# A change to a kernel

A Trainium2 kernel in raw Bass. Each change is traced through the code before it is run; then its result is given, and at the end why.

## The inputs

From the reference program:

~~~python
D_MODEL = 1024
BATCH = 1
SEQ = 256
DEPTH = 2
PLE_DIM = 256
SC_WIDTH = 512
SC_CONV = 3
GLA_HEADS = 4
GLA_DK = 64
GLA_DV = 128
GLA_GATE_RANK = 16
GLA_TAU = 16.0
GLA_CHUNK = 64
MLA_HEADS = 4
MLA_NOPE = 128
MLA_ROPE = 64
MLA_V = 128
MLA_Q_RANK = 256
MLA_KV_RANK = 128
ROPE_THETA = 10000.0
Q_BLOCK = 128
N_GROUPS = 8
EXPERTS_PER_GROUP = 8
N_EXPERTS = N_GROUPS * EXPERTS_PER_GROUP
TOP_K = 2
EXPERT_HIDDEN = 256
MOE_BLOCK = 128
DN_ALPHA = (2 * DEPTH) ** 0.25
DN_BETA = (8 * DEPTH) ** -0.25
LN_EPS = 1e-5
RMS_EPS = 1e-6
GLA_QK = GLA_HEADS * GLA_DK
GLA_VW = GLA_HEADS * GLA_DV
MLA_QK = MLA_NOPE + MLA_ROPE
MLA_VW = MLA_HEADS * MLA_V
IN_SPLIT_SIZES = (SC_WIDTH, SC_WIDTH, SC_WIDTH,
                  GLA_QK, GLA_QK, GLA_VW, GLA_GATE_RANK, GLA_VW,
                  MLA_Q_RANK, MLA_KV_RANK, MLA_ROPE,
                  D_MODEL, D_MODEL, D_MODEL)
BR_WIDTH = SC_WIDTH + GLA_VW + MLA_VW
kernel_name = "hybrid_conv_gla_mla_hmoe_deepnorm"
~~~

The reference program's inputs, by name, type and shape:

~~~text
x: float32 [1, 256, 1024]
p: float32 [2, 1, 256, 256]
positions: int32 [1, 256]
ln0_g: float32 [1024]
ln0_b: float32 [1024]
w_in: float32 [2, 1024, 6608]
w_conv: float32 [2, 3, 512]
w_gla_gate: float32 [2, 16, 256]
b_gla_gate: float32 [2, 256]
gla_norm_g: float32 [2, 128]
mla_q_norm_g: float32 [2, 256]
mla_kv_norm_g: float32 [2, 128]
w_uq: float32 [2, 256, 768]
w_ukv: float32 [2, 128, 1024]
w_br: float32 [2, 1536, 1024]
w_o: float32 [2, 1024, 1024]
ln1_g: float32 [2, 1024]
ln1_b: float32 [2, 1024]
w_grp: float32 [2, 1024, 8]
b_grp: float32 [2, 8]
w_exp: float32 [2, 1024, 8, 8]
b_exp: float32 [2, 8, 8]
w_gate: float32 [2, 64, 1024, 256]
w_up: float32 [2, 64, 1024, 256]
w_down: float32 [2, 64, 256, 1024]
ln2_g: float32 [2, 1024]
ln2_b: float32 [2, 1024]
w_ple_gate: float32 [2, 1024, 1024]
b_ple_gate: float32 [2, 1024]
w_ple_up: float32 [2, 256, 1024]
ln3_g: float32 [2, 1024]
ln3_b: float32 [2, 1024]
~~~

## The kernel

This version passes the check below. Parts that the changes do not touch are left out, as marked.

~~~python
from contextlib import ExitStack
import numpy as np
import concourse.bass as bass
from concourse import mybir
F32 = mybir.dt.float32
I32 = mybir.dt.int32
U32 = mybir.dt.uint32
ALU = mybir.AluOpType
ACT = mybir.ActivationFunctionType
AX = mybir.AxisListType
D, SEQ, DEPTH, PLE = 1024, 256, 2, 256
T, K = SEQ // 128, D // 128
# ... lines 13 to 16 left out
ALPHA = float((2 * DEPTH) ** 0.25)
# ... lines 18 to 47 left out
JOBS += ["pu0", "pTr", "x2T0_hi", "pu1", "pg00", "x2T0_lo", "x2T1_hi", "pg10", "none", "x2T1_lo", "pg11", "none",
# ... lines 49 to 58 left out
TAIL = ["p", "pup", "pgw00", "pgw01", "pgw10", "pgw11", "bple", "ln2", "ln3"]
# ... lines 60 to 66 left out
def plan():
    order, last, landings, over_landings, layers = list(range(RING)), {}, {}, {}, []
    last[order[-1]], landings[order[-1]] = 0, 1
    for L in range(DEPTH):
# ... lines 71 to 94 left out
IDLE = {"first LayerNorm": 3, "first x": 1, "first xT": 1, "router": 0, "second LayerNorm": 6}
ROUND_LINKS, OVER_LINKS, TABLE_LINKS = 0, 0, 15
PAIRS = (MID - 2) // 2
def build(nc, a):
    ctx = ExitStack()
    with ctx:
        def sb(name, shape, dt=F32):
            return ctx.enter_context(nc.sbuf_tensor(name, shape, dt))
        def sem(name):
            return ctx.enter_context(nc.semaphore(name))
        ring = sb("ring", [128, RING, SLOT])
        x = sb("x", [128, T, D])
        xT = sb("xT", [128, K, SEQ])
# ... lines 108 to 121 left out
        wlr = mats[:, 0:128].rearrange("p (k n) -> p k n", k=K)
        gnorm = mats[:, 128:256]
        wr = mats[:, 256:832].rearrange("p (k n) -> p k n", k=K)
# ... lines 125 to 131 left out
        st6 = sb("st6", [128, T, 2, 6])
        mv = sb("mv", [128, T, 2])
        rstd = sb("rstd", [128, T])
        NS = 19592
        S = sb("scratch", [128, NS])
# ... lines 137 to 218 left out
        wr_bias = v2(oAc + 2 * NLG, K, NLG)
        x1T = [xT[:, :, 0:128], pads[:, 0:1024].rearrange("p (k n) -> p k n", k=K)]
# ... lines 221 to 232 left out
        xgT = pads[:, 0:1024].rearrange("p (k n) -> p k n", k=K)
        ysb = mats[:, 0:1024]
        silu = pads[:, 1024:1280]
        hperm = pads[:, 1280:1536].rearrange("p (c n) -> p c n", c=2)
        hT = pads[:, 1536:1792].rearrange("p (c n) -> p c n", c=2)
        PwT = pads[:, 1792:2048]
        Psel = [pads[:, 2048 + 256 * i:2304 + 256 * i].rearrange("p (t n) -> p t n", t=T) for i in range(2)]
        lg = pads[:, 1024:1168].rearrange("p (t n) -> p t n", t=T)
        rt = pads[:, 1168:1296].rearrange("p (t n) -> p t n", t=T)
        asg = pads[:, 1296:1424].rearrange("p (t n) -> p t n", t=T)
        alpha_ident = pads[:, 1424:1552]
        big = [pads[:, 1024 * i:1024 * i + 1024].rearrange("p (a b) -> p a b", a=OVER) for i in range(2)]
        oe = sb("oe", [128, OVER + 1], I32)
        idx = sb("idx", [128, 4, 8], U32)
        used[0] = slot0 + 2 * SLOT
        pT = v2(area(512), 2, SEQ)
        pus = v2(area(2048), 2, T, 512)
        pgs = v2(area(2048), 2, T, 512)
        ps = ctx.enter_context(nc.psum_tensor("ps", [128, 8, 512], F32))
        full = [sem(f"job_full{p}") for p in range(4)]
        free = [sem(f"job_free{p}") for p in range(4)]
        landed = [sem(f"landed{i}") for i in range(SLOTS)]
        over_landed = [sem(f"over_landed{i}") for i in range(SLOTS)]
        ring_free = sem("ring_free")
        x_ready = sem("x_ready")
        small = sem("small_loads")
        pre = [sem("first_x0"), sem("first_x1")]
        pre_pos, pre_vec = sem("first_positions"), sem("first_vec")
        x_begun = sem("x_begun")
        ln0_full, lnT_ready, xfinal = sem("ln0_full"), sem("lnT_ready"), sem("x_final")
        wgg_zero = sem("wgg_zero")
        inv_ready, pads_zero = sem("inv_ready"), sem("pads_zero")
        consts, ident_ready = sem("consts"), sem("ident_ready")
        dve_chain, act_chain = sem("dve_chain"), sem("act_chain")
        pool_chain = sem("pool_chain")
        ev = {n: sem(n) for n in (
            "lat_squares lat_normed kr_ready zabs_ready lnz_ready "
            "bcum_ready exps_ready gla_in_ready ktF_ready qr_ready "
            "ya_ready max0_ready exp0_ready "
            "soft0_ready max1_ready exp1_ready soft1_ready o_squares "
            "xp0_ready xp_ready xp_high_ready gmax_ready gexp_ready dtop_ready etop_ready asg0_ready asg_ready over_ready table_ready "
            "alpha_ready acc_begun router_sums_ready "
            "first_rv silu_ready_rs cs_ready ang_ready").split()}
        dve_steps = sem("dve_steps")
        for n in DVE_STEPS:
            ev[n] = dve_steps
        ws_ready, xs_ready = sem("weight_sums"), sem("x_sums")
        rv_full, rv_read = sem("rv_products"), sem("rv_products_read")
        cx_full, cx_read = sem("cx_products"), sem("cx_products_read")
        product_full, product_read = sem("product_full"), sem("product_read")
        branch_full, branch_read = sem("branch_products"), sem("branch_products_read")
        branch_ws, ys_ready = sem("branch_weight_sums"), sem("y_sums")
        sig_ready = sem("sig_ready")
        gate_summed, merged_ready = sem("gate_summed"), sem("merged_ready")
        sig_used, pgs_sig = sem("sig_used"), sem("ple_sigmoid")
        P_ready, gathered, xg_a, xg_d = sem("P_ready"), sem("gathered"), sem("xg_by_act"), sem("xg_by_dve")
        pwt_full, pwt_ready = sem("pwt_full"), sem("pwt_ready")
        h_full, silu_ready, h_ready = sem("h_full"), sem("silu_ready"), sem("h_ready")
        ht_full, ht_ready = sem("ht_full"), sem("ht_ready")
        y_low, y_full, y_ready, y_high = sem("y_low_full"), sem("y_full"), sem("y_ready"), sem("y_high")
# ... lines 293 to 298 stand in the diff
        first_rank, second_logits, first_P = sem("first_rank"), sem("second_logits"), sem("first_P")
        gathered_low = sem("gathered_low")
        weights_ready = sem("weights_ready")
        def bank(p, i=0):
            return 2 * (p % 4) + i
        def job(name):
            n = JOBS.index(name)
            return n % 4, len([j for j in JOBS[n % 4:n:4] if j != "none"])
        def pair(name):
            p = job(name)[0]
            return ps[:, 2 * p:2 * p + 2, :].rearrange("p a b -> p (a b)")
        def half(name, i):
            return ps[:, 2 * job(name)[0] + i, :]
        def wait_full(eng, name, L):
            p, i = job(name)
            eng.wait_ge(full[p], L * JOBS_OF[p] + (i + 1))
        def wait_free(eng, name, L):
            p, i = job(name)
            eng.wait_ge(free[p], L * JOBS_OF[p] + (i + 1))
        def wait_read(eng, name, L):
            p, i = job(name)
            eng.wait_ge(free[p], L * JOBS_OF[p] + (i + 2))
        def unit_pos(name):
            return UNITS.index(name) if name in UNITS else TAIL0 + TAIL.index(name)
        def slot_ap(i):
            if i < RING:
                return ring[:, i, :]
            if i == XSLOT:
                return x.rearrange("p t d -> p (t d)")
            o = slot0 + SLOT * (i - RING)
            return S[:, o:o + SLOT]
        def unit(name, L):
            return slot_ap(PLAN[L]["slots"][unit_pos(name)])
        def wait_unit(eng, name, L):
            q = unit_pos(name)
            eng.wait_ge(landed[PLAN[L]["slots"][q]], 16 * PLAN[L]["land"][q])
        def wait_ln3(eng, L):
            if L:
                wait_unit(eng, "ln3", L - 1)
            else:
                eng.wait_ge(landed[PLAN[0]["carried"]], 16)
        def once(eng, name, L):
            if name in DVE_STEPS:
                eng.wait_ge(dve_steps, len(DVE_STEPS) * L + DVE_STEPS.index(name) + 1)
            else:
                eng.wait_ge(ev[name], L + 1)
        def alone(eng):
            eng.sem_inc(passed, 1)
        class Chain:
            def __init__(self, eng, s):
                self.eng, self.s, self.base, self.c = eng, s, 0, 0
            def link(self, ins):
                self.c += 1
                ins.then_inc(self.s, 1)
                self.eng.wait_ge(self.s, self.base + self.c)
        def xT_turn(L, rnd, t):
            return 6 * L + 2 * rnd + t + 1
        def power(L, what, t=0):
# ... lines 357 to 360 left out
        def _(sp):
# ... lines 362 to 409 left out
            for L in range(DEPTH):
# ... lines 411 to 434 left out
                def load(q, n, experts, arrived, step=None, skipped=0):
# ... lines 436 to 444 left out
                    src = src.rearrange("e (p k) n -> p (e k n)", k=K) if n < 8 else \
# ... lines 446 to 499 left out
                for i, name in enumerate(TAIL):
# ... lines 501 to 508 left out
                    elif name.startswith("pgw"):
                        rows_unit(q, L, a["w_ple_gate"], 512 * int(name[4]), 4, 512 * int(name[3]), 512)
                    elif name == "bple":
# ... lines 512 to 520 left out
        def _(pool):
# ... lines 522 to 546 left out
            def rsqrt_of_norm(L, what, t, n):
                pool.wait_ge(power_in, n)
                rsqrt(rstd[:, t:t + 1], mv[:, t, 1:2], LN_EPS, power(L, what, t))
# ... lines 550 to 563 left out
            for L in range(DEPTH):
# ... lines 565 to 568 left out
                for i in range(3):
                    for t in range(T):
                        rsqrt_of_norm(L, f"ln{i + 1}", t, 6 * L + 2 * i + t + 3)
                    if i == 1 and L + 1 < DEPTH:
# ... lines 573 to 576 left out
        def _(pe):
            mm = pe.matmul
            def start_job(name, L):
                wait_free(pe, name, L)
            def end_job(name, ins):
                ins.then_inc(full[job(name)[0]], 1)
            def fm(name, units, L, nk=K, rhs=None, release=True):
                for un in units:
                    wait_unit(pe, un, L)
                start_job(name, L)
                per = nk // len(units)
                w = [unit(un, L).rearrange("p (k n) -> p k n", k=per) for un in units]
                out = pair(name)
                for m in range(4):
                    for k in range(nk):
                        ins = mm(out[:, m * SEQ:m * SEQ + SEQ], w[k // per][:, k % per, m * 128:m * 128 + 128],
# ... lines 593 to 598 left out
            def tm_tile(name, units, L, ncols, t):
                if t == 0:
                    for un in units:
                        wait_unit(pe, un, L)
                    start_job(name, L)
                w = [unit(un, L)[:, 0:4 * ncols].rearrange("p (k n) -> p k n", k=4) for un in units]
                for k in range(K):
                    ins = mm(half(name, t)[:, 0:ncols], xT[:, k, 128 * t:128 * t + 128], w[k // 4][:, k % 4, :],
                             start=(k == 0), stop=(k == K - 1))
# ... lines 608 to 622 left out
            def product(out, lhsT, rhs, more=False, signal=None):
                last = lhsT.shape[1] - 1
                for k in range(last + 1):
                    ins = mm(out, lhsT[:, k, :], rhs[:, k, :], start=(k == 0 and not more), stop=(k == last),
                             skip_group_check=True)
# ... lines 628 to 632 left out
            def quarters(name, L):
                return [unit(f"{name}{i}", L).rearrange("p (k n) -> p k n", k=4) for i in range(2)]
            def blocks(ap):
                return ap.rearrange("p (k n) -> p k n", k=4)
            def keep_clock(out, n):
                for _ in range(n):
                    mm(out, ident[:, :], ident[:, :].unsqueeze(1).to_broadcast([128, out.shape[1], 128]), start=True, stop=True)
            def transposes_of_x(prefix, rnd, L, t):
                for n, part in enumerate(("lo", "hi")):
                    name = f"{prefix}{t}_{part}"
                    start_job(name, L)
                    if n == 0:
                        pe.wait_ge(x_ready, xT_turn(L, rnd, t) + 1)
                    for kk in range(4):
                        k = 4 * n + kk
                        ins = pe.transpose(half(name, 0)[:, kk * 128:kk * 128 + 128],
                                           x[:, t, k * 128:k * 128 + 128], ident[:, :])
                        if kk == 0:
                            flush(ins)
                    end_job(name, ins)
# ... lines 653 to 655 left out
            def tm_quarter(name, unit_names, lhsT, L, t, n, between=None):
                start_job(name, L)
                for k in range(K):
                    un = unit_names[2 * n + k // 4]
                    if t == 0 and k % 4 == 0:
                        wait_unit(pe, un, L)
                    w = unit(un, L).rearrange("p (k n) -> p k n", k=4)
                    ins = mm(half(name, 0), lhsT[:, k, 128 * t:128 * t + 128], w[:, k % 4, :],
                             start=(k == 0), stop=(k == K - 1))
                    if k == 0:
                        flush(ins)
                    if between is not None and k in between:
                        between[k]()
                end_job(name, ins)
# ... lines 670 to 674 left out
            transposes_of_x("xT", 0, 0, 0)
            pe.wait_ge(lnT_ready, 1)
            keep_clock(ps[:, 7, :].rearrange("p (a n) -> p a n", a=4), IDLE["first xT"])
            for L in range(DEPTH):
                wait_xT("xT", L, 0)
                tm_tile("lat", ("lat0", "lat1"), L, LAT, 0)
                pe_release(2 if L else 0)
                transposes_of_x("xT", 0, L, 1)
                x11, x12, x22 = xT[:, 0:4, 0:128], xT[:, 4:8, 0:128], xT[:, 4:8, 128:256]
# ... lines 684 to 690 left out
                wait_xT("xT", L, 1)
# ... lines 692 to 694 left out
                fm("gqk", ("gqk0", "gqk1"), L, rhs=xT, release=False)
# ... lines 696 to 700 left out
                for k in range(K):
                    j, n = k % 4, (LR if k == K - 1 else 32)
                    ins = mm(pair("glr")[32 * j:32 * j + n, 0:SEQ], wl[:, LR * k:LR * k + n], xT[:, k, :],
# ... lines 704 to 709 left out
                for i in range(2):
                    ins = mm(pair("z")[:, i * SEQ:i * SEQ + SEQ], wgg[:, i * 128:i * 128 + 128], glrT,
# ... lines 712 to 744 left out
                wuq = unit("uq", L)[:, 0:2 * MH * (NOPE + ROPE)].rearrange("p (k h n) -> p k h n", k=2, h=MH)
                first = True
                for h in range(MH):
                    for k in range(2):
                        ins = mm(pair("qn")[:, h * SEQ:h * SEQ + SEQ], wuq[:, k, h, 0:NOPE], cqT[:, k, :],
# ... lines 750 to 755 left out
                for t in range(T):
                    for k in range(2):
                        ins = mm(half("qr", t)[:, 0:MH * ROPE], cqT[:, k, 128 * t:128 * t + 128],
# ... lines 759 to 761 left out
                wukv = unit("ukv", L)[:, 0:MH * (NOPE + MV)].rearrange("p (h n) -> p h n", h=MH)
                start_job("kn", L)
                for h in range(MH):
                    ins = mm(pair("kn")[:, h * SEQ:h * SEQ + SEQ], wukv[:, h, 0:NOPE], ckvT, start=True, stop=True)
                end_job("kn", ins)
                start_job("vv", L)
                for t in range(T):
                    ins = mm(half("vv", t), ckvT[:, 128 * t:128 * t + 128], wukv[:, :, NOPE:NOPE + MV],
# ... lines 770 to 781 left out
                end_job("ktT", mm(half("ktT", 1)[:, 0:2 * NLG], ones[:, :], router_sums, start=True, stop=True))
                fm("ab", ("ab0", "ab1"), L, rhs=xT)
# ... lines 784 to 795 left out
                for t in range(T):
                    for h in range(GH):
                        o = (t * GH + h) * 128
                        ins = mm(pair("AT")[:, o:o + 128], ke[:, h // 2, 128 * t:128 * t + 128],
                                 qpad[:, h, 128 * t:128 * t + 128], start=True, stop=True)
                end_job("AT", ins)
                def scores(name, t, nkeys):
                    start_job(name, L)
                    for h in range(MH):
                        o = h * nkeys
                        mm(pair(name)[:, o:o + nkeys], qnT[:, h, 128 * t:128 * t + 128], knT[:, h, 0:nkeys],
                           start=True, stop=False)
                        ins = mm(pair(name)[:, o:o + nkeys], qrT[:, h // 2, 128 * t:128 * t + 128],
# ... lines 809 to 815 left out
                def increments(name, chunks):
                    start_job(name, L)
                    for c in chunks:
                        p0, t = 64 * (c % 2), c // 2
                        for i in range(2):
                            ins = mm(half(name, c % 2)[:, i * 256:i * 256 + 256], kt[p0:p0 + 64, t, i, :],
# ... lines 822 to 864 left out
                for t in range(T):
                    for h in range(GH):
                        o = half("glao", t)[:, h * 128:h * 128 + 128]
                        ins = mm(o, ATm[:, t, h, :], vg[:, t, h * 128:h * 128 + 128], start=True, stop=True,
                                 skip_group_check=True)
                        for cc in range(2):
                            c = 2 * t + cc
                            if c:
                                ins = mm(o[64 * cc:64 * cc + 64, :], qpad[:, h, 64 * c:64 * c + 64],
                                         St[:, c - 1, h // 2, (h % 2) * 128:(h % 2) * 128 + 128],
                                         start=False, stop=True, skip_group_check=True)
# ... lines 876 to 887 left out
                for h in range(MH):
                    o = h * SEQ
                    ins = mm(pair("yc")[:, o:o + SEQ], vm[:, 0, h * 128:h * 128 + 128], pT0[:, h, :],
                             start=True, stop=True, skip_group_check=True)
                    if h == 0:
                        flush(ins)
                    ins = mm(pair("yc")[:, o + 128:o + 256], vm[:, 1, h * 128:h * 128 + 128], pT1[:, h, :],
                             start=False, stop=True, skip_group_check=True)
# ... lines 896 to 906 left out
                def gate(n, b):
                    g = 3 * L + n
                    w11, t3, w21, w22 = (unit(f"gate_{b}{i}", L).rearrange("p (k n) -> p k n", k=4)
# ... lines 910 to 935 left out
                def branch(n, b, last):
                    g = 3 * L + n
                    w0, w1 = (unit(f"wbr_{b}{h}", L).rearrange("p (k n) -> p k n", k=4) for h in range(2))
# ... lines 939 to 992 left out
                tm_quarter("wo00", wo, xT, L, 0, 0, {3: lambda: wait_read(pe, "mT0_hi", L)})
                merged_transposes(1, 0)
                merged_transposes(1, 1)
                tm_quarter("wo01", wo, xT, L, 0, 1)
# ... lines 997 to 1008 left out
                def logits(t, n):
# ... lines 1010 to 1013 left out
                    for k in range(4 * n, 4 * n + 4):
                        ins = mm(out[:, 0:NLG], x1T[t][:, k, :], wr[:, k, :], start=(k == 0), stop=(k == K - 1))
# ... lines 1016 to 1021 left out
                def rank_of_first_tile():
# ... lines 1023 to 1025 left out
                    mm(r[:, 0:NE], tri[:, :], asg[:, 0, :], start=True, stop=True, skip_group_check=True)
                    mm(r[:, NE:3 * NE], ones[:, :], asg[:, 0, :].unsqueeze(1).to_broadcast([128, 2, NE]),
                       start=False, stop=False, skip_group_check=True).then_inc(first_rank, 1)
# ... lines 1029 to 1031 left out
                tm_quarter("wo10", wo, xT, L, 1, 0, {3: first_tile_mixed})
# ... lines 1033 to 1035 left out
                tm_quarter("wo11", wo, xT, L, 1, 1, {3: lambda: mixed_transposes(1, 0), 6: rank_of_first_tile})
                pe_release(2)
                def begin_acc(t):
# ... lines 1039 to 1041 left out
                    for n in range(2):
# ... lines 1043 to 1049 left out
                        ins = mm(half(f"acc{t}", n), alpha_ident, x[:, t, 512 * n:512 * n + 512],
                                 start=True, stop=True, skip_group_check=True)
# ... lines 1052 to 1059 left out
                def gather_of_first_tile():
# ... lines 1061 to 1063 left out
                    for k in range(K):
                        mm(ps[:, k // 4, (k % 4) * 128:(k % 4) * 128 + 128], xT[:, k, 0:128], Psel[0][:, 0, :],
                           start=(k % 4 == 0), stop=False, skip_group_check=True)
                def gather_of_second_tile(c):
                    pe.wait_ge(P_ready, c)
                    once(pe, "xp_ready", L)
                    for k in range(K):
                        if k == 4:
                            once(pe, "xp_high_ready", L)
                        ins = mm(ps[:, k // 4, (k % 4) * 128:(k % 4) * 128 + 128], xT[:, k, 128:256], Psel[0][:, 1, :],
                                 start=False, stop=True, skip_group_check=True)
# ... lines 1075 to 1081 left out
                mm(r[:, NE:2 * NE], tri[:, :], asg[:, 1, :], start=False, stop=True, skip_group_check=True)
                end_job("rank", mm(r[:, 2 * NE:3 * NE], ones[:, :], asg[:, 1, :], start=False, stop=True,
                                   skip_group_check=True))
# ... lines 1085 to 1092 left out
                def gather(c, pb):
                    pe.wait_ge(P_ready, c)
                    for k in range(K):
                        for t in range(T):
                            ins = mm(ps[:, k // 4, (k % 4) * 128:(k % 4) * 128 + 128], xT[:, k, 128 * t:128 * t + 128],
# ... lines 1098 to 1104 left out
                def gate_up(s, arrived, count, step=0, first=False, between=None, taken=None):
                    for i in range(2):
                        w = [slot_of(s, 4 * i + j, arrived, count, step).rearrange("p (k n) -> p k n", k=K)
                             for j in range(4)]
                        for k in range(K):
                            if taken is not None and i == 0 and k % 4 == 0:
                                pe.wait_ge(xg_a if k == 0 else xg_d, taken)
                            for j in range(4):
                                ins = mm(ps[32 * j:32 * j + 32, 2, i * 256:i * 256 + 256],
                                         xgT[:, k, 32 * j:32 * j + 32], w[j][:, k, :],
                                         start=(k == 0), stop=(k == K - 1))
                                if i == 0 and k == 0 and j == 0 and not first:
                                    ins.then_inc(ring_free, 1)
                                if i == 1 and k == K - 1 and j == 2:
# ... lines 1119 to 1137 left out
                def down(s, arrived, count, step=0, parted=False):
# ... lines 1139 to 1145 left out
                    for n, cc in order:
# ... lines 1147 to 1152 left out
                        for j in range(4):
                            ins = mm(ps[32 * j:32 * j + 32, n, :], hT[:, cc, 32 * j:32 * j + 32],
                                     w[j][:, cc, n * 512:n * 512 + 512], start=(cc == 0), stop=(cc == 1),
                                     skip_group_check=parted)
# ... lines 1157 to 1160 left out
                def combine(c, alone_behind=False, ends=False):
                    pe.wait_ge(y_ready, c)
                    pe.wait_ge(pwt_ready, c)
                    for t in range(T):
                        for n in range(2):
# ... lines 1166 to 1169 left out
                            ins = mm(half(f"acc{t}", n), PwT[:, 128 * t:128 * t + 128],
                                     ysb[:, n * 512:n * 512 + 512], start=False, stop=True, skip_group_check=True)
# ... lines 1172 to 1179 left out
                def p_transposes():
                    start_job("pTr", L)
                    wait_unit(pe, "p", L)
                    pin = unit("p", L)[:, 0:T * PLE].rearrange("p (t n) -> p t n", t=T)
# ... lines 1184 to 1203 left out
                            combine(c + 1)
                    if first:
                        gather_of_second_tile(c0 + 1)
                        wait_read(pe, "rank", L)
                    else:
                        gather(c0 + 1, 0)
                    gate_up(s0, landed, "land", first=True, taken=c0 + 1)
                    with pe.Fori(0, PAIRS) as g:
                        for uu in range(2):
                            turn(uu, g * 2 + (c0 + uu), g)
                    turn(MID - 2, c0 + MID - 2, 0, ends)
                    hidden_transposes(c0 + MID)
                    weight_transposes(c0 + MID, 1)
                    down(s0 + MID - 1, landed, "land", parted=ends)
                    combine(c0 + MID, True, ends)
                section(0, False)
                once(pe, "over_ready", L)
                alone(pe)
                n_over = pe.value_load(oe[0:1, OVER:OVER + 1], min_val=0, max_val=OVER)
                with pe.If(n_over > 0):
                    with pe.Fori(0, OVERG // 2) as g:
                        for uu in range(2):
                            c = g * 2 + (L * ALLG + MID + uu + 1)
                            gather(c, 0)
                            gather_taken(c)
                            gate_up(MID + uu, over_landed, "over", g, first=True)
                            hidden_transposes(c)
                            weight_transposes(c, 0)
                            down(MID + uu, over_landed, "over", g)
                            combine(c, True)
                with pe.Else():
                    pe.drain()
                    for sm in (gathered_low, gathered, pwt_full, h_full, ht_full, y_low, y_full, combined):
                        pe.sem_inc(sm, OVERG)
                section(MID + OVERG, True)
                def ple_up(n, t):
                    if t == 0:
                        start_job(f"pu{n}", L)
                    w = unit("pup", L).rearrange("p (k n) -> p k n", k=2)
                    for k in range(2):
                        ins = mm(half(f"pu{n}", t), pT[:, k, 128 * t:128 * t + 128],
                                 w[:, k, n * 512:n * 512 + 512], start=(k == 0), stop=(k == 1))
                    if t == T - 1:
                        end_job(f"pu{n}", ins)
                wait_read(pe, "pTr", L)
                wait_unit(pe, "pup", L)
                for t in range(T):
                    ple_up(0, t)
                transposes_of_x("x2T", 2, L, 0)
                ple_up(1, 0)
                wait_xT("x2T", L, 0)
                pgw = [f"pgw{n}{i}" for n in range(2) for i in range(2)]
                def second_tile():
                    transposes_of_x("x2T", 2, L, 1)
                    ple_up(1, 1)
                    pe_release(2)
                tm_quarter("pg00", pgw, xT, L, 0, 0, {3: second_tile})
                tm_quarter("pg01", pgw, xT, L, 0, 1)
# ... lines 1262 to 1269 stand in the diff
            ch = Chain(act, act_chain)
            link = ch.link
            def done(name, ins):
                ins.then_inc(free[job(name)[0]], 1)
            def copy_out(name, L, dst, src):
                wait_full(act, name, L)
                done(name, act.copy(dst, src))
            for t in range(T):
                act.dma_start(x[:, t, :], a["x"][0, 128 * t:128 * t + 128, :]).then_inc(pre[t], 16)
            act.sem_inc(x_begun, 1)
            act.dma_start(ln0rows, a["ln0"].rearrange("g (k p) -> (g k) p", p=128)).then_inc(pre_vec, 16)
            act.dma_start(posi[:, :], a["positions"][0].rearrange("(t p) -> p t", p=128),
                           allow_slow_non_contiguous=True).then_inc(pre_pos, 16)
            act.wait_ge(ident_ready, 1)
            act.activation(junk[:, 0, 0:1], ident[:, 0:1], ACT.Identity)
            def xT_low(prefix, L, t, gb):
                name = f"{prefix}{t}_lo"
                wait_full(act, name, L)
                for k in range(4):
                    ins = act.activation(xT[:, k, 128 * t:128 * t + 128], half(name, 0)[:, k * 128:k * 128 + 128],
                                         ACT.Identity, scale=gb[:, k:k + 1], bias=gb[:, K + k:K + k + 1])
                done(name, ins)
            act.wait_ge(lnT_ready, 1)
            xT_low("xT", 0, 0, lnT)
            xT_low("xT", 0, 1, lnT)
            act.wait_ge(ev["ang_ready"], 1)
            act.activation(sin[:, :, :], sin[:, :, :], ACT.Sin)
            act.activation(cos[:, :, :], cos[:, :, :], ACT.Sin).then_inc(ev["cs_ready"], 1)
            for L in range(DEPTH):
                if L:
                    xT_low("xT", L, 1, lnT)
                wait_full(act, "grP", L)
                act.copy(rs[:, 1, :, :].rearrange("p h n -> p (h n)"), half("grP", 0)).then_inc(ev["first_rv"], 1)
                wait_read(act, "lat", L)
                for t in range(T):
                    act.activation(junk[:, 3 * t:3 * t + 2, :].rearrange("p a n -> p (a n)"), lat[:, t, 0:QR], ACT.Square, scale=QR ** -0.5,
                                   accum_out=st[:, 2 * t:2 * t + 1])
                    ins = act.activation(junk[:, 3 * t + 2, :], lat[:, t, QR:QR + KVR], ACT.Square, scale=KVR ** -0.5,
                                         accum_out=st[:, 2 * t + 1:2 * t + 2])
                ins.then_inc(ev["lat_squares"], 1)
                wait_full(act, "gqk", L)
                act.wait_ge(consts, 1)
                act.mul(qk[:, 0:2, :].rearrange("p a n -> p (a n)"), half("gqk", 0), DK ** -0.5)
                ins = act.copy(qk[:, 2:4, :].rearrange("p a n -> p (a n)"), half("gqk", 1))
                done("gqk", ins)
                once(act, "lat_squares", L)
                copy_out("glr", L, glrT, pair("glr")[:, 0:SEQ])
                once(act, "zabs_ready", L)
                link(act.activation(za, za, ACT.Exp, scale=-1.0))
                act.activation(za, za, ACT.Ln, bias=1.0).then_inc(ev["lnz_ready"], 1)
                wait_read(act, "vecT", L)
                wait_full(act, "latT", L)
                for i in range(2):
                    act.mul(cqT[:, i, :], pair("latT")[:, i * SEQ:i * SEQ + SEQ], vecT[:, 14 + i:15 + i])
                ins = act.mul(ckvT, pair("latT")[:, 2 * SEQ:3 * SEQ], vecT[:, 16:17])
                done("latT", ins)
                copy_out("krT", L, krT.rearrange("p a n -> p (a n)"), pair("krT")[:, 0:512])
                once(act, "bcum_ready", L)
# ... lines 1328 to 1373 left out
                for t in range(T):
                    copy_out(f"mT{t}_lo", L, xT[:, 0:4, 128 * t:128 * t + 128],
# ... lines 1376 to 1379 left out
                def permuted(t, k0, k1):
                    act.wait_ge(xfinal, xT_turn(L, 1, t))
                    return act.copy(xT[:, k0:k1, 128 * t:128 * t + 128],
                                    x[:, t, :].rearrange("p (q k) -> p k q", k=K)[:, k0:k1, :])
# ... lines 1384 to 1386 left out
                permuted(0, 0, K).then_inc(ev["xp0_ready"], 1)
# ... lines 1388 to 1398 left out
                permuted(1, 4, K).then_inc(ev["xp_high_ready"], 1)
# ... lines 1400 to 1443 left out
                for t in range(T):
                    for n in range(2):
                        if (t, n) == (1, 1) and L + 1 < DEPTH:
                            xT_low("xT", L + 1, 0, lnT)
                        if (t, n) == (1, 1) and L + 1 == DEPTH:
                            act.wait_ge(last_half, 1)
                            act.activation(pgs[:, 1, 1, 0:256], pgs[:, 1, 1, 0:256], ACT.Sigmoid).then_inc(pgs_sig, 1)
                            wait_read(act, "pg11", L)
                            act.activation(pgs[:, 1, 1, 256:512], pgs[:, 1, 1, 256:512], ACT.Sigmoid).then_inc(pgs_sig, 1)
                            continue
                        wait_read(act, f"pg{t}{n}", L)
                        act.activation(pgs[:, n, t, :], pgs[:, n, t, :], ACT.Sigmoid).then_inc(pgs_sig, 1)
        @block.vector
        def _(dve):
# ... lines 1458 to 1465 left out
            def ln_stats(src, t, h):
                link(dve.bn_stats(st6[:, t, h, :], src[:, t, 512 * h:512 * h + 512]))
            def moments(t):
                dve.bn_aggr(mv[:, t, :], st6[:, t, :, :]).then_inc(power_in, 1)
            def normalise_x(src, L, what, t):
                dve.wait_ge(power_out, power(L, what, t))
                dve.tensor_scalar(x[:, t, :], src[:, t, :], mv[:, t, 0:1], rstd[:, t:t + 1],
# ... lines 1473 to 1480 left out
            def rows_of(name, L):
                return unit(name, L).rearrange("p (g d) -> p g d", g=2)
            def rows_ln3(L):
                return rows_of("ln3", L - 1) if L else rows(PLAN[0]["carried"])
            def xT_high(prefix, L, t, gb):
                name = f"{prefix}{t}_hi"
                wait_full(dve, name, L)
                for k in range(4, K):
                    ins = dve.tensor_scalar(xT[:, k, 128 * t:128 * t + 128],
                                            half(name, 0)[:, (k - 4) * 128:(k - 3) * 128],
                                            gb[:, k:k + 1], gb[:, K + k:K + k + 1], ALU.mult, ALU.add)
                done(name, ins)
            for t in range(T):
                dve.wait_ge(pre[t], 16)
                for h in range(2):
                    ln_stats(x, t, h)
                moments(t)
# ... lines 1498 to 1501 left out
            xT_high("xT", 0, 0, lnT)
# ... lines 1503 to 1522 left out
            for L in range(DEPTH):
                xT_high("xT", L, 1, lnT)
# ... lines 1525 to 1528 left out
                x11, x12 = xT[:, 0:4, 0:128], xT[:, 4:8, 0:128]
                x21, x22 = xT[:, 0:4, 128:256], xT[:, 4:8, 128:256]
# ... lines 1531 to 1570 left out
                r0, r1, v0, v1 = (unit(n_, L) for n_ in ("gr0", "gr1", "gv0", "gv1"))
# ... lines 1572 to 1600 left out
                for i in range(2):
                    for c in range(4):
                        o = slice(64 * c, 64 * c + 64)
# ... lines 1604 to 1610 left out
                link(dve.tensor_tensor(wr_bias, wr, vecT[:, 25:33].unsqueeze(2).to_broadcast([128, K, NLG]), ALU.mult))
                dve.tensor_reduce(router_sums[:, 0:NLG], wr_bias.rearrange("p k n -> p n k"), AX.X, ALU.add)
                link(dve.tensor_tensor(wr, wr, vecT[:, 17:25].unsqueeze(2).to_broadcast([128, K, NLG]), ALU.mult))
# ... lines 1614 to 1620 left out
                for h in range(GH):
                    o = slice(64 * (h % 2), 64 * (h % 2) + 64)
# ... lines 1623 to 1657 left out
                ins = dve.scalar_tensor_tensor(wr, sums[:, NLG:2 * NLG].unsqueeze(1).to_broadcast([128, K, NLG]),
# ... lines 1659 to 1661 left out
                c0, c1, x0, x1 = (unit(n_, L) for n_ in ("ac0", "ac1", "ax0", "ax1"))
# ... lines 1663 to 1734 left out
                def weight_sum(n, b, i):
                    g = 3 * L + n
                    w11, w12, w21, w22 = (unit(f"gate_{b}{j}", L) for j in ("00", "10", "01", "11"))
# ... lines 1738 to 1801 left out
                def branch_weight_sum(n, b, i):
                    w0, w1 = (unit(f"wbr_{b}{h}", L).rearrange("p (k n) -> p k n", k=4) for h in range(2))
# ... lines 1804 to 1828 left out
                def merged_high(t):
                    wait_full(dve, f"mT{t}_hi", L)
                    done(f"mT{t}_hi", dve.tensor_copy(xT[:, 4:8, 128 * t:128 * t + 128],
# ... lines 1832 to 1934 left out
                def residual(t, n):
                    name, o = f"wo{t}{n}", slice(512 * n, 512 * n + 512)
# ... lines 1937 to 1941 left out
                    ln_stats(x, t, n)
                def centre_and_gain(t):
# ... lines 1944 to 1946 left out
                    dve.wait_ge(power_in, 6 * L + t + 3)
                    dve.scalar_tensor_tensor(x[:, t, :], x[:, t, :], mv[:, t, 0:1], rows_of("ln1", L)[:, 0, :],
                                             ALU.subtract, ALU.mult).then_inc(x_ready, 1)
                def scale_and_bias(t):
                    dve.wait_ge(x_ready, xT_turn(L, 1, t) + 1)
                    dve.wait_ge(power_out, power(L, "ln1", t))
                    for c in ((slice(0, D),) if t == 0 else (slice(0, 512), slice(512, D))):
# ... lines 1954 to 2012 left out
                moments(0)
# ... lines 2014 to 2019 left out
                one_hot(0, slice(0, 4), 0).then_inc(first_P, 1)
                residual(1, 1)
                moments(1)
# ... lines 2023 to 2027 left out
                one_hot(1, slice(0, 4), 0).then_inc(P_ready, 1)
# ... lines 2029 to 2055 left out
                weigh_P(slice(0, 4), 0)
# ... lines 2057 to 2096 left out
                def section(s0, m0):
                    c0 = L * ALLG + s0
                    take_gather(c0 + 1)
                    build_P(slice(4 * m0 + 4, 4 * m0 + 8), 1, c0 + 2)
                    weigh_P(slice(4 * m0 + 4, 4 * m0 + 8), 1)
# ... lines 2102 to 2111 left out
                            take_PwT(c)
                            take_down(c)
                            build_P(bass.ds(g * (4 * ROUND) + 4 * (m0 + uu + 2), 4), uu, c + 2)
                            weigh_P(bass.ds(g * (4 * ROUND) + 4 * (m0 + uu + 2), 4), uu)
                        assert ch.c == ROUND_LINKS
                    ch.base, ch.c = begun + PAIRS * ROUND_LINKS, 0
                    take_hidden(c0 + MID - 1)
                    take_gather(c0 + MID)
                    take_PwT(c0 + MID - 1)
                    take_down(c0 + MID - 1)
                    take_hidden(c0 + MID)
                    take_PwT(c0 + MID)
                    take_down(c0 + MID)
                section(0, 0)
                start = ch.base + ch.c
                n_over = dve.value_load(oe[0:1, OVER:OVER + 1], min_val=0, max_val=OVER)
                with dve.If(n_over > 0):
                    ch.base, ch.c = start, 0
                    dve.wait_ge(combined, L * (ALLG - 1) + MID)
                    table()
                    alone(dve)
                    assert ch.c == TABLE_LINKS
                    with dve.Fori(0, OVERG) as g:
                        ch.base, ch.c = g * OVER_LINKS + (start + TABLE_LINKS), 0
                        c = g + (L * ALLG + MID + 1)
                        build_P(bass.ds(g * 4 + NE, 4), 0, c)
                        weigh_P(bass.ds(g * 4 + NE, 4), 0)
                        take_gather(c)
                        take_hidden(c)
                        take_PwT(c)
                        take_down(c)
                        assert ch.c == OVER_LINKS
                with dve.Else():
                    dve.drain()
                    for sm, n in ((P_ready, 1), (weights_ready, 1), (xg_d, 1), (pwt_ready, 1), (y_high, 1), (h_ready, 1)):
                        dve.sem_inc(sm, n * OVERG)
                    dve.sem_inc(dve_chain, TABLE_LINKS)
                    dve.sem_inc(ev["table_ready"], 1)
                ch.base, ch.c = start + TABLE_LINKS + OVERG * OVER_LINKS, 0
                build_P(slice(4 * MID, 4 * MID + 4), 0, L * ALLG + MID + OVERG + 1)
                weigh_P(slice(4 * MID, 4 * MID + 4), 0)
                section(MID + OVERG, MID)
                for t in range(T):
                    wait_full(dve, f"acc{t}", L)
                    for h in range(2):
                        link(dve.bn_stats(st6[:, t, h, :], half(f"acc{t}", h)))
                    moments(t)
                for t in range(T):
                    dve.wait_ge(power_out, power(L, "ln2", t))
                    ins = dve.tensor_scalar(x[:, t, :], pair(f"acc{t}"), mv[:, t, 0:1], rstd[:, t:t + 1],
                                            ALU.subtract, ALU.mult)
                    ins.then_inc(x_ready, 1)
                    dve.wait_ge(x_ready, xT_turn(L, 2, t) + 1)
                    dve.sem_inc(free[job(f"acc{t}")[0]], 1)
                for t in range(T):
                    xT_high("x2T", L, t, vecT[:, 33:49])
                wait_unit(dve, "ln2", L)
                for t in range(T):
# ... lines 2170 to 2200 stand in the diff
                    link(dve.scalar_tensor_tensor(x[:, t, :], x[:, t, :], mv[:, t, 0:1], v[:, 0, :], ALU.subtract, ALU.mult))
                    dve.wait_ge(power_out, power(L, "ln3", t))
                    for n in range(2):
                        o = slice(512 * n, 512 * n + 512)
                        dve.scalar_tensor_tensor(x[:, t, o], x[:, t, o], rstd[:, t:t + 1], v[:, 1, o],
                                                 ALU.mult, ALU.add).then_inc(out_half, 1)
                last = L + 1 == DEPTH
                link(dve.tensor_copy(lnT[:, :], vecT[:, 49:65]))
                ple(0, 0)
                ple(0, 1)
                moments(0)
# ... lines 2212 to 2220 stand in the diff
                    ple(1, 0)
                    xT_high("xT", L + 1, 0, lnT)
                    ple(1, 1)
                    moments(1)
                    normalise_x(x, L, "ln3", 1)
def kernel(**inputs):
    import concourse.bacc as bacc
    from concourse.bass_utils import run_bass_kernel_spmd
    arr = {k: np.ascontiguousarray(v) for k, v in inputs.items()}
    lay = {
        "x": arr["x"], "positions": arr["positions"],
        "p": arr["p"].reshape(DEPTH, SEQ, PLE),
        "ln0": np.stack([arr["ln0_g"], arr["ln0_b"]]),
        "w_exp": arr["w_exp"].reshape(DEPTH, D, NE), "b_exp": arr["b_exp"].reshape(DEPTH, NE),
        "w_gate": arr["w_gate"].reshape(DEPTH * NE, D, HID), "w_up": arr["w_up"].reshape(DEPTH * NE, D, HID),
        "w_down": arr["w_down"].reshape(DEPTH * NE, HID, D),
    }
    for i in (1, 2, 3):
        lay[f"ln{i}"] = np.stack([arr[f"ln{i}_g"], arr[f"ln{i}_b"]], axis=1)
    for n in ("w_in", "w_conv", "w_gla_gate", "b_gla_gate", "gla_norm_g", "mla_q_norm_g", "mla_kv_norm_g", "w_uq",
              "w_ukv", "w_br", "w_o", "w_grp", "b_grp", "w_ple_gate", "b_ple_gate", "w_ple_up"):
        lay[n] = arr[n]
    nc = bacc.Bacc("TRN2", target_bir_lowering=False, num_devices=1)
    aps = {n: nc.dram_tensor(f"in_{n}", v.shape, mybir.dt.from_np(v.dtype), kind="ExternalInput").ap()
           for n, v in lay.items()}
    aps["out"] = nc.dram_tensor("out", (1, SEQ, D), F32, kind="ExternalOutput").ap()
    build(nc, aps)
    r = run_bass_kernel_spmd(nc, [{f"in_{n}": v for n, v in lay.items()}], core_ids=[0])
    return r.results[0]["out"]
~~~

## The check

Each version is built for the chip and then run in the instruction-level simulator with its race detector on. The run must end, and the outputs must be finite and agree with the reference within bounds. A version can fail by a data race, a semaphore race, a deadlock, NaN or inf, wrong values, a read of memory that it has not written, or a refusal by the build. The simulator fills memory that was never written with NaN and refuses most reads of bytes that still belong to an earlier tile.

## Change 1, to the kernel above

~~~diff
--- before.py
+++ after.py
@@ -293,6 +293,7 @@
         combined, last_parts = sem("combined"), sem("last_down_parts")
         out_done = sem("out_done")
         last_half, out_half = sem("last_half"), sem("out_half")
+        last_low = sem("last_product_low")
         passed = sem("waits_passed")
         power_in, power_out = sem("power_in"), sem("power_out")
         eps_added, mixed = sem("eps_added"), sem("mixed")
@@ -1262,8 +1263,20 @@
                 wait_xT("x2T", L, 1)
                 tm_quarter("pg10", pgw, xT, L, 1, 0)
                 pe_release(2)
-                tm_quarter("pg11", pgw, xT, L, 1, 1,
-                           {3: lambda: transposes_of_x("xT", 0, L + 1, 0)} if L + 1 < DEPTH else None)
+                def last_quarter_in_eighths():
+                    start_job("pg11", L)
+                    w = [unit(un, L).rearrange("p (k n) -> p k n", k=4) for un in pgw[2:4]]
+                    for c in (slice(0, 256), slice(256, 512)):
+                        for k in range(K):
+                            ins = mm(half("pg11", 0)[:, c], xT[:, k, 128:256], w[k // 4][:, k % 4, c],
+                                     start=(k == 0), stop=(k == K - 1), skip_group_check=True)
+                        if c.start == 0:
+                            ins.then_inc(last_low, 1)
+                    end_job("pg11", ins)
+                if L + 1 < DEPTH:
+                    tm_quarter("pg11", pgw, xT, L, 1, 1, {3: lambda: transposes_of_x("xT", 0, L + 1, 0)})
+                else:
+                    last_quarter_in_eighths()
                 pe_release(2)
         @block.scalar
         def _(act):
@@ -2170,31 +2183,35 @@
                     gain_and_bias(rows_of("ln2", L), L, 2, t)
                 wait_unit(dve, "bple", L)
                 wait_read(dve, "pu1", L)
-                def ple(t, n):
+                def ple(t, n, stats=True):
                     o, name = slice(512 * n, 512 * n + 512), f"pg{t}{n}"
                     wait_full(dve, name, L)
                     done(name, dve.tensor_tensor(pgs[:, n, t, :], half(name, 0), unit("bple", L)[:, o], ALU.add))
                     dve.wait_ge(pgs_sig, 4 * L + 2 * t + n + 1)
                     link(dve.tensor_tensor(pgs[:, n, t, :], pgs[:, n, t, :], pus[:, n, t, :], ALU.mult))
                     link(dve.scalar_tensor_tensor(x[:, t, o], x[:, t, o], ALPHA, pgs[:, n, t, :], ALU.mult, ALU.add))
-                    ln_stats(x, t, n)
+                    if stats:
+                        ln_stats(x, t, n)
+                def quarter_stats(i):
+                    link(dve.bn_stats(st6[:, i // 2, i % 2, :], x[:, 1, 256 * i:256 * i + 256]))
                 def last_ple():
-                    wait_full(dve, "pg11", L)
                     for i in range(2):
                         c = slice(256 * i, 256 * i + 256)
+                        o = x[:, 1, 512 + 256 * i:768 + 256 * i]
+                        if i == 0:
+                            dve.wait_ge(last_low, 1)
+                        else:
+                            wait_full(dve, "pg11", L)
                         ins = dve.tensor_tensor(pgs[:, 1, 1, c], half("pg11", 0)[:, c], unit("bple", L)[:, 512:1024][:, c],
                                                 ALU.add)
                         if i == 0:
                             ins.then_inc(last_half, 1)
                         else:
                             done("pg11", ins)
-                    for i in range(2):
-                        c = slice(256 * i, 256 * i + 256)
-                        o = x[:, 1, 512 + 256 * i:768 + 256 * i]
                         dve.wait_ge(pgs_sig, 4 * L + 4 + i)
                         link(dve.tensor_tensor(pgs[:, 1, 1, c], pgs[:, 1, 1, c], pus[:, 1, 1, c], ALU.mult))
                         link(dve.scalar_tensor_tensor(o, o, ALPHA, pgs[:, 1, 1, c], ALU.mult, ALU.add))
-                    ln_stats(x, 1, 1)
+                        quarter_stats(2 + i)
                 def final_norm(t):
                     v = rows_ln3(DEPTH)
                     dve.wait_ge(power_in, 6 * L + 4 + t + 3)
@@ -2212,9 +2229,11 @@
                 if last:
                     wait_ln3(dve, DEPTH)
                     final_norm(0)
-                    ple(1, 0)
+                    ple(1, 0, False)
+                    quarter_stats(0)
+                    quarter_stats(1)
                     last_ple()
-                    moments(1)
+                    dve.bn_aggr(mv[:, 1, :], st6.rearrange("p t h s -> p (t h) s")).then_inc(power_in, 1)
                     final_norm(1)
                 else:
                     normalise_x(x, L, "ln3", 0)
~~~

### Trace

1. The diff by hunk.
- Names: adds semaphore `last_low`.
- PE: in the last layer, `tm_quarter("pg11", ...)` becomes `last_quarter_in_eighths`. This runs two column groups, 0:256 and 256:512, of `half("pg11", 0)` over k = 0..7, and increments `last_low` after the first group.
- DVE helpers: `ple` gains `stats`, and `quarter_stats(i)` writes `st6[:, i // 2, i % 2, :]` from 256 columns of `x[:, 1]`.
- DVE `last_ple`: the two loops are fused. Half 0 waits on `last_low` and half 1 on pg11's full count.
- DVE tail: `ple(1, 0, False)`, four quarter statistics, and a `bn_aggr` over four groups.

2. Are the matmul operands right? `w` is built from `pgw[2:4]`, which is pgw10 and pgw11. The old quarter used `unit_names[2 * n + k // 4]` with n = 1, giving the same two units. The moving slice `w[k // 4][:, k % 4, c]` is 128×256 and the stationary slice `xT[:, k, 128:256]` is 128×128. The output is 256 fp32 columns, 1 KiB inside one 2 KiB bank. `tm_quarter` waits for units only at t == 0, and the earlier `pg01` call did that wait for these two units. The operands agree with the old ones.

3. Does the second `start=True` spoil the first half? At c = 256:512, k = 0, the start clears the has_written bits of the whole bank on all written quadrants. The Trainium skill's PSUM page says only bits are cleared, not data. Columns 0:256 had their last accumulation at k = 7 of the first group and no later matmul adds to them. Their values stand.

4. Semaphore values. L = 1 is the only layer that runs this code, so `last_low` goes 0 to 1 once and the wait for 1 has one source. `start_job` and `end_job` are still called once each, so pg11's full and free counts do not move. The increment is on the matmul itself, so it signals that matmul's completion, and the matmuls complete in program order.

5. Could the fused loop deadlock with ACT? For L = 1, i = 0, DVE adds, increments `last_half`, then waits `pgs_sig >= 8`. ACT has made 4 + 3 = 7 increments, waits `last_half` 1, applies the sigmoid to columns 0:256 and makes 8. DVE proceeds, adds half 1 and calls `done`. ACT's `wait_read(act, "pg11", L)` passes and `pgs_sig` becomes 9 = 4L + 4 + 1. There is no cycle.

6. Statistics. `quarter_stats(0)` and `(1)` write `st6[:, 0, ...]`, which held tile 0's statistics. The reader was `moments(0)`. `final_norm(0)` waits `power_in >= 6L + 7` = 13. The count is 2 from the first norm, 6 from layer 0, and 5 in layer 1 up to ln3 tile 0, which gives 13. The old reader is finished before the overwrite. `quarter_stats(2)` reads x columns 512:768 and `(3)` reads 768:1024, each after the linked update of those columns. `quarter_stats(0)` and `(1)` read 0:512 after the linked update in `ple(1, 0, False)`. Four equal groups of 256 give the mean and variance of 1024. `st6.rearrange("p t h s -> p (t h) s")` is a contiguous [128, 4, 6], and every `bn_stats` is linked before `bn_aggr`. `power_in` receives its 14th increment, which `final_norm(1)` and the Pool expect.

7. The dropped `flush(ins)`. `tm_quarter` calls it at k == 0 and the new function does not. A `pe_release(2)` stands just before, after `pg10`. The bodies of `flush` and `pe_release` are left out, so whether a slot release is delayed cannot be settled. A late release could matter only to a load still outstanding in the last layer, and the plan of those loads is also left out. Nothing printed shows a failure here.

8. PSUM bank of pg11. `half("pg11", 0)` is `ps[:, 2 * p, :]`, one bank of 512 fp32 on 128 partitions. After the first group's k = 7, PE goes straight on to eight more matmuls into columns 256:512 of that same bank. There is no wait between the groups. DVE meanwhile does:
`dve.wait_ge(last_low, 1)`
then `dve.tensor_tensor(pgs[:, 1, 1, c], half("pg11", 0)[:, c], ...)`, a read of columns 0:256.
Is this read ordered against PE's second group? The only increment it waits on precedes that group. `wait_full(dve, "pg11", L)` is reached only at i = 1. So nothing orders it.

9. Does the disjointness of the columns help? The PSUM page says it does not: a TensorE write and a VectorE read of one bank and quadrant collide even at disjoint columns, and the guard must be by bank × quadrant. Both accesses cover all four quadrants. The old code waited for pg11 full before either half was read, and that removed wait is what kept the two engines apart.

10. Can the times overlap? Each group is at least 8 × 256 = 2048 streamed columns, about 0.85 µs at 2.4 GHz even at one column per cycle. The read of 256 fp32 elements from PSUM takes roughly 0.3 to 0.4 µs. DVE also has `ple(1, 0, False)` and two statistics to finish after pg10, so it may arrive during the second group or after it. The arrival is not constrained by any line. For an ordering-based detector the pair is unordered on every schedule. A detector that compares bytes only, or a late DVE, would let it through.

11. Other banks. pg10 sits in a different job slot from pg11, since adjacent quarters use separate jobs, and its read is guarded by its own full count. ACT's sigmoids touch only `pgs` in SBUF: 0:256 by ACT while DVE later writes 256:512, disjoint bytes. These add nothing.

12. Weighing. Values, counts and statistics come out right, and the missing `flush` stays open but unproved. The fault supported by printed lines is the DVE read of pg11's bank behind `last_low` while PE writes the bank's other half. The forecast is a PSUM bank conflict between PE and DVE, reported as a race. The remaining doubt is whether timing or byte granularity hides it.

Verdict before the run: it fails with a data race (chance of passing: 24 in 100).

### Result

The version failed with a data race.

~~~text
PsumBankConflict: PSUM bank conflict (core 0): DVE READ(ps) and the earlier PE WRITE(ps) both use PSUM bank 4, partitions 0-31, and nothing orders them: the earlier instruction is PE instruction #4462 and engine DVE is only synchronized with PE instructions through #4454.
Prior Instruction I-6607 :  PE Matmult out=[dt.float32@ps_set+2304:[[4096, 128], [1, 256]]] in=[dt.float32@ring_set+18176:[[24576, 128], [1, 256]], dt.float32@xT_set+1920:[[2048, 128], [1, 128]]] start_tensor_calc=False stop_tensor_calc=True tile_size=(128, 128) tile_position=(0, 0)  update:S[job_full2]++1
Current Instruction I-9400 : DVE TensorTensor wait:S[last_product_low]>=1 out=[dt.float32@scratch_set+9352:[[19592, 128], [1, 256]]] in=[dt.float32@ps_set+2048:[[4096, 128], [1, 256]], dt.float32@ring_set+23040:[[24576, 128], [1, 256]]] op=AluOpType.add  update:S[last_half]++1
~~~

## Trying a fix

Steps 8 and 9 found it: PE #4462 writes `ps+2304`, the second group, while the DVE read of `ps+2048` knows PE only through #4454 via `last_product_low`. Both use bank 4. Job `pg11` also owns bank 5, so the second group can move there and keep the early read.

~~~diff
--- before.py
+++ after.py
@@ -1269,5 +1269,5 @@
                     for c in (slice(0, 256), slice(256, 512)):
                         for k in range(K):
-                            ins = mm(half("pg11", 0)[:, c], xT[:, k, 128:256], w[k // 4][:, k % 4, c],
+                            ins = mm(half("pg11", c.start // 256)[:, c], xT[:, k, 128:256], w[k // 4][:, k % 4, c],
                                      start=(k == 0), stop=(k == K - 1), skip_group_check=True)
                         if c.start == 0:
@@ -2203,5 +2203,5 @@
                         else:
                             wait_full(dve, "pg11", L)
-                        ins = dve.tensor_tensor(pgs[:, 1, 1, c], half("pg11", 0)[:, c], unit("bple", L)[:, 512:1024][:, c],
+                        ins = dve.tensor_tensor(pgs[:, 1, 1, c], half("pg11", i)[:, c], unit("bple", L)[:, 512:1024][:, c],
                                                 ALU.add)
                         if i == 0:
~~~

The low read stays in bank 4 while the second group writes bank 5, and the high read waits for the full count. `start_job("pg11", L)` covers the whole pair, so the earlier user of bank 5 should be finished. No count changes. The remaining risks are a left-out user of that bank, the missing `flush`, or a second fault in the four-group statistics; these look small. Chance of passing: 88 in 100.

The patched version passed the check.

The run confirms the bank move: with the second group in bank 5, nothing writes bank 4 after `last_low`. The patched version was not run on a chip. The patch cures the fault and adds no wait; it gives up nothing of the change. Making PE wait on `last_half` before the second group would also order the accesses, but would forbid their overlap. The two hunks were tested only together.

## Why change 1 failed

The deciding rule is the Trainium skill's PSUM page: two engines must be ordered per bank × quadrant, even at disjoint columns. Before the change, `wait_full(dve, "pg11", L)` stood ahead of both reads and protected them. A chip would be harmed whenever the accesses overlap: that page gives a `PSUM_COLLISION`, status 1004, and mostly wrong data for the reader. No chip run is shown.

The trace in hindsight. The forecast was right; steps 8 and 9 decided it. Step 10 is false in "a late DVE, would let it through": the message rests on order, "nothing orders them", as that step's own previous sentence says. Step 11's "since adjacent quarters use separate jobs" does not prove its true conclusion, because separate jobs can share a slot: `JOBS` puts pg11 three entries after pg10, so the slots differ by 3 modulo 4; with pg11 in slot 2, pg10 is in slot 3. The counts 13, 14, 8 and 9 and the 2048 columns recount correctly. Step 7 rested on the left-out `flush` and `pe_release`; the patched version also lacks `flush` there and passed, so that doubt is settled for this check. The failing run settled the doubt about a byte-only detector.

To carry over. When a consumer on another engine is released after part of a PSUM result, check whether the producer still writes that same bank and quadrant after the signalling matmul. Disjoint columns do not separate them; an ordering wait, another bank or another quadrant does.
